# A change to a kernel

A Trainium2 kernel in Tile. Each change is traced through the code before it is run; then its result is given, and at the end why.

## The inputs

From the reference program:

~~~python
D_MODEL = 1024
BATCH = 1
SEQ = 2048
DEPTH = 1
CHUNK = 64
D_MIX = D_MODEL
D_A = D_MIX // 2
D_B = D_MIX - D_A
A_HEADS = 4
A_BLOCK = 128
A_HEAD_DIM = D_A // A_HEADS
B_HEADS = 4
B_DK = D_B // 2
B_DV = D_B
B_HEAD_K = B_DK // B_HEADS
B_HEAD_V = B_DV // B_HEADS
B_GATE_RANK = 16
B_GATE_TAU = 16.0
D_FF = 4 * D_MODEL
D_IN = 2 * D_A + 2 * B_DK + 2 * B_DV + B_GATE_RANK
EPS = 1e-6
kernel_name = "hybrid_gmlp_gla_sqrelu_sandwich"
_drawn_inputs = setup_inputs
def setup_inputs(seed: int = 0) -> dict:
    key = jax.random.key(seed)
    ks = jax.random.split(key, 20)
    n = jax.random.normal
    def gain(k, d):
        return 1.0 + 0.05 * n(k, (DEPTH, d), jnp.float32)
    return {
        "x": n(ks[0], (BATCH, SEQ, D_MODEL), jnp.float32),
        "pre_mix_g": gain(ks[1], D_MODEL),
        "w_in": n(ks[2], (DEPTH, D_MODEL, D_IN), jnp.float32) * D_MODEL ** -0.5,
        "gmlp_ln_g": gain(ks[3], D_A),
        "gmlp_ln_b": 0.02 * n(ks[4], (DEPTH, D_A), jnp.float32),
        "gmlp_ws": n(ks[5], (DEPTH, A_HEADS, A_BLOCK, A_BLOCK), jnp.float32) * A_BLOCK ** -0.5,
        "gmlp_bs": 1.0 + 0.1 * n(ks[6], (DEPTH, A_HEADS, A_BLOCK), jnp.float32),
        "gmlp_out_g": gain(ks[7], D_A),
        "gla_gate_w": n(ks[8], (DEPTH, B_GATE_RANK, B_DK), jnp.float32) * B_GATE_RANK ** -0.5,
        "gla_gate_b": 0.5 * n(ks[9], (DEPTH, B_DK), jnp.float32),
        "gla_out_g": gain(ks[10], B_DV),
        "w_out": n(ks[11], (DEPTH, D_MIX, D_MODEL), jnp.float32) * D_MIX ** -0.5,
        "post_mix_g": gain(ks[12], D_MODEL),
        "pre_ff_g": gain(ks[13], D_MODEL),
        "w_ff1": n(ks[14], (DEPTH, D_MODEL, D_FF), jnp.float32) * D_MODEL ** -0.5,
        "w_ff2": n(ks[15], (DEPTH, D_FF, D_MODEL), jnp.float32) * D_FF ** -0.5,
        "post_ff_g": gain(ks[16], D_MODEL),
    }
def setup_inputs(seed=0):
    import zlib
    import numpy as np
    out = dict(_drawn_inputs(seed))
    spreads = {}
    factors = {'gmlp_ln_g': 10.357,
     'gmlp_ln_b': 25.083,
     'gla_out_g': 2.869,
     'gmlp_bs': 3.854,
     'gmlp_out_g': 2.971}
    for name, (base, spread) in spreads.items():
        noise = np.random.default_rng([zlib.crc32(name.encode()), seed]).standard_normal(out[name].shape)
        drawn = base * np.exp(spread * noise) if base else spread * noise
        out[name] = __import__('jax').numpy.asarray(drawn.astype(out[name].dtype))
    for name, factor in factors.items():
        out[name] = (out[name] * factor).astype(out[name].dtype)
    return out
~~~

## The kernel

This version passes the check below.

~~~python
from contextlib import ExitStack
import numpy as np
import concourse.bass as bass
import concourse.tile as tile
from concourse import mybir
from concourse._compat import with_exitstack
F32 = mybir.dt.float32
F32R = mybir.dt.float32r
U32 = mybir.dt.uint32
AF = mybir.ActivationFunctionType
ALU = mybir.AluOpType
PSUM = bass.MemoryType.PSUM
DRAM = bass.MemoryType.DRAM
P = 128
D = 1024
S = 2048
KT = D // P
DFF = 4 * D
EPS = 1e-6
TB = 512
NB = S // TB
TPB = TB // P
NT = S // P
HALF = 1024
NH = S // HALF
TPH = HALF // P
FG = 4
NBIG = 40
NW = 6
NG = DFF // (P * FG)
GROUPS = {
    "vb": [(1536, 512)],
    "q": [(1024, 256), (2560, 16)],
    "k": [(1280, 256)],
    "g": [(2048, 512)],
    "v": [(512, 512)],
    "u": [(0, 512)],
}
def run_together(main, jobs, width=2, rate=1):
    active = []
    turn = 0
    for todo in main:
        for _ in range(rate if todo is None else todo):
            while len(active) < width and jobs:
                active.append(jobs.pop(0)())
            if not active:
                break
            turn %= len(active)
            if next(active[turn], "end") == "end":
                active.pop(turn)
            else:
                turn += 1
@with_exitstack
def trunk(
    ctx: ExitStack, tc, x, xt, pre_mix_g, w_in, ln_g, ln_b, wst, bst, out_g, gate_w, gate_b,
    w_out, post_mix_g, pre_ff_g, w1, w2, post_ff_g, tri, sel, mask, ident_in, out,
):
    nc = tc.nc
    v, a, pe, pool, dma = nc.vector, nc.scalar, nc.tensor, nc.gpsimd, nc.sync
    ctx.enter_context(tc.manual_schedule(engines={mybir.EngineType.PE}))
    cst = ctx.enter_context(tc.tile_pool(name="cst", bufs=1))
    big = ctx.enter_context(tc.tile_pool(name="big", bufs=NBIG))
    dram = ctx.enter_context(tc.tile_pool(name="dram", bufs=1, space=DRAM))
    ps = ctx.enter_context(tc.tile_pool(name="ps", bufs=4, space=PSUM))
    outp = ctx.enter_context(ExitStack())
    wp = outp.enter_context(tc.tile_pool(name="wp", bufs=1, reuse_waits="tile"))
    mixp = ctx.enter_context(ExitStack())
    mix = mixp.enter_context(tc.tile_pool(name="mix", bufs=1, side="right", reuse_waits="tile"))
    h_d = [dram.tile([P, D], F32, name=f"h_d{i}") for i in range(NT)]
    ht_d = [dram.tile([P, KT, TB], F32, name=f"ht_d{b}") for b in range(NB)]
    mhalf = cst.tile([P, 4], F32, name="mhalf")
    v.memset(mhalf, -0.5)
    gpre = cst.tile([P, KT], F32, name="gpre")
    dma.dma_start(gpre, pre_mix_g)
    ident = cst.tile([P, P], F32, name="ident")
    outg = cst.tile([P, KT], F32, name="outg")
    fgt = cst.tile([P, KT], F32, name="fgt")
    def slot(name, dt=F32):
        return big.tile([P, 512], dt, name=name, tag="big")
    def split_lo(out_lo, src, hi):
        v.tensor_tensor(out_lo, src, hi.bitcast(F32), ALU.subtract)
    def mm3(ps, ahi, alo, bhi, blo, start, stop):
        pe.matmul(ps, ahi, blo, start=start, stop=False)
        pe.matmul(ps, ahi, bhi, start=False, stop=False)
        pe.matmul(ps, alo, bhi, start=False, stop=stop)
    def bank(name, tag="mx"):
        return ps.tile([P, 512], F32, name=name, tag=tag)
    def rsqrt(small, ss, n, scale, name):
        r = small.tile([P, n], F32, name=f"rs_{name}", tag="rs", bufs=6)
        v.tensor_scalar(r, ss, scale, EPS, ALU.mult, ALU.add)
        pool.tensor_tensor(r, r, mhalf[:, :n], ALU.pow)
        return r
    lng = mix.tile([P, 512], F32, name="lng")
    lnb = mix.tile([P, 512], F32, name="lnb")
    gw = mix.tile([16, 256], F32, name="gw")
    gb = mix.tile([P, 256], F32, name="gb")
    wt = mix.tile([P, 512], F32, name="wt")
    bs = mix.tile([P, 4], F32, name="bs")
    msk = mix.tile([P, P], U32, name="msk")
    trif = mix.tile([P, 260], F32, name="trif")
    trir = mix.tile([P, 260], F32R, name="trir")
    stm = [mix.tile([P, 512], F32, name=f"stm{i}") for i in range(2)]
    qtm = [mix.tile([P, 512], F32, name=f"qtm{i}") for i in range(2)]
    pg = wp.tile([P, D], F32, name="pg")
    def consts():
        dma.dma_start(ident, ident_in)
        dma.dma_start(gw, gate_w)
        dma.dma_start(gb, gate_b.partition_broadcast(P))
        dma.dma_start(msk, mask)
        dma.dma_start(trif[:, 0:256], tri)
        dma.dma_start(trif[:, 256:258], sel)
        dma.dma_start(lng, ln_g.partition_broadcast(P))
        dma.dma_start(lnb, ln_b.partition_broadcast(P))
        dma.dma_start(wt, wst)
        dma.dma_start(bs, bst)
        dma.dma_start(outg, out_g)
        dma.dma_start(fgt, pre_ff_g)
        dma.dma_start(pg, post_mix_g.partition_broadcast(P))
        v.tensor_copy(trir[:, 0:258], trif[:, 0:258])
        v.memset(wt.rearrange("p (h i) -> p h i", h=4)[64:P, :, 0:64], 0.0)
        for s in stm + qtm:
            v.memset(s, 0.0)
    def stage(name):
        return wp.tile([P, 512], F32, name=name, tag="ws", bufs=4)
    def load_y(b, k):
        xs = stage(f"xt_{b}_{k}")
        dma.dma_start(xs, xt[k * P:(k + 1) * P, b * TB:(b + 1) * TB])
        hi, lo = slot(f"yh_{b}_{k}", F32R), slot(f"yl_{b}_{k}", F32R)
        a.activation(hi, xs, AF.Copy, scale=gpre[:, k:k + 1])
        v.scalar_tensor_tensor(lo, xs, gpre[:, k:k + 1], hi.bitcast(F32), ALU.mult, ALU.subtract)
        return hi, lo
    def load_w(name, src, cols, k, gain=None):
        st = stage(f"ws_{name}_{k}")
        at = 0
        for c0, c in cols:
            dma.dma_start(st[:, at:at + c], src[k * P:(k + 1) * P, c0:c0 + c])
            at += c
        hi = wp.tile([P, 512], F32R, name=f"wh_{name}_{k}", tag="wh", bufs=NW)
        lo = wp.tile([P, 512], F32R, name=f"wl_{name}_{k}", tag="wl", bufs=NW)
        hi, lo, st = hi[:, :at], lo[:, :at], st[:, :at]
        if gain is None:
            a.copy(hi, st)
            split_lo(lo, st, hi)
        else:
            a.activation(hi, st, AF.Copy, scale=gain)
            v.scalar_tensor_tensor(lo, st, gain, hi.bitcast(F32), ALU.mult, ALU.subtract)
        return hi, lo
    def product(name, ks, lhs, rhs, evac, todo=None):
        pss = None
        for k in ks:
            wh, wl = rhs(k)
            lh = [lhs(k, t) for t in range(TPB)]
            if pss is None:
                pss = [bank(f"pp_{name}_{t}", "mm") for t in range(TPB)]
            for t in range(TPB):
                mm3(pss[t][:, :wh.shape[-1]], *lh[t], wh, wl, k == ks[0], k == ks[-1])
            if k == ks[-1]:
                for t in range(TPB):
                    evac(t, pss[t][:, :wh.shape[-1]])
            yield todo
    def stats_x(b):
        ss = mix.tile([P, TPB], F32, name=f"ssx{b}", tag="ssx", bufs=2)
        for t in range(TPB):
            xr = wp.tile([P, D], F32, name=f"xr_{b}_{t}", tag="xr", bufs=2)
            i = b * TPB + t
            dma.dma_start(xr, x[i * P:(i + 1) * P, :])
            a.activation(xr, xr, AF.Square, accum_out=ss[:, t:t + 1])
        r = mix.tile([P, TPB], F32, name=f"rx{b}", tag="rx", bufs=2)
        v.tensor_scalar(r, ss, 1.0 / D, EPS, ALU.mult, ALU.add)
        pool.tensor_tensor(r, r, mhalf[:, :TPB], ALU.pow)
        return r
    z = {}
    ab = {}
    state = None
    def put(i, src, part):
        pt = bank(f"pt{i}_{part}")
        for k in range(4):
            pe.transpose(pt[:, k * P:(k + 1) * P], src[:, k * P:(k + 1) * P], ident)
        hi, lo = slot(f"abh{i}_{part}", F32R), slot(f"abl{i}_{part}", F32R)
        a.copy(hi, pt)
        split_lo(lo, pt, hi)
        ab[i, part] = (hi, lo)
    def gla(i):
        nonlocal state
        qlr, kk, vb, sg = z.pop(("q", i)), z.pop(("k", i)), z.pop(("vb", i)), z.pop(("g", i))
        p0 = bank(f"lt{i}")
        pe.transpose(p0[0:16, 0:P], qlr[:, 256:272], ident)
        lrt = mix.tile([16, P], F32, name=f"lrt{i}", tag="lrt", bufs=2)
        v.tensor_copy(lrt, p0[0:16, 0:P])
        yield
        p1 = bank(f"gt{i}")
        pe.matmul(p1[:, 0:256], lrt, gw, start=True, stop=True)
        xs = mix.tile([P, 256], F32, name=f"xs{i}", tag="xs", bufs=2)
        v.tensor_tensor(xs, p1[:, 0:256], gb, ALU.add)
        e = mix.tile([P, 256], F32, name=f"e{i}", tag="e", bufs=2)
        a.activation(e, xs, AF.Abs)
        a.activation(e, e, AF.Exp, scale=-1.0)
        a.activation(e, e, AF.Ln, bias=1.0)
        v.scalar_tensor_tensor(xs, xs, 0.0, e, ALU.min, ALU.subtract)
        lah = mix.tile([P, 256], F32R, name=f"lah{i}", tag="lah", bufs=2)
        lal = mix.tile([P, 256], F32R, name=f"lal{i}", tag="lal", bufs=2)
        v.tensor_copy(lah, xs)
        split_lo(lal, xs, lah)
        yield
        p2 = bank(f"cm{i}")
        for n, m in ((0, 0), (256, P)):
            pe.matmul(p2[:, n:n + 256], trir[:, m:m + P], lal, start=True, stop=False)
            pe.matmul(p2[:, n:n + 256], trir[:, m:m + P], lah, start=False, stop=True)
        p3 = bank(f"dc{i}")
        for hf in range(2):
            sl = slice(hf * P, (hf + 1) * P)
            pe.matmul(p3[:, 2 * hf:2 * hf + 2], lal[:, sl], trir[:, 256:258], start=True, stop=False)
            pe.matmul(p3[:, 2 * hf:2 * hf + 2], lah[:, sl], trir[:, 256:258], start=False, stop=True)
        e1 = mix.tile([P, 256], F32, name=f"e1_{i}", tag="e1", bufs=1)
        e2 = mix.tile([P, 256], F32, name=f"e2_{i}", tag="e2", bufs=1)
        e3 = mix.tile([P, 256], F32, name=f"e3_{i}", tag="e3", bufs=1)
        dec = mix.tile([P, 4], F32, name=f"dec{i}", tag="dec", bufs=3)
        a.activation(e1, p2[:, 0:256], AF.Exp)
        a.activation(e2, p2[:, 0:256], AF.Exp, scale=-1.0)
        a.activation(e3, p2[:, 256:512], AF.Exp)
        a.activation(dec, p3[:, 0:4], AF.Exp)
        qe = mix.tile([P, 256], F32, name=f"qe{i}", tag="qe", bufs=2)
        ke = mix.tile([P, 256], F32, name=f"ke{i}", tag="ke", bufs=2)
        kd = mix.tile([P, 256], F32, name=f"kd{i}", tag="kd", bufs=2)
        v.scalar_tensor_tensor(qe, qlr[:, 0:256], 0.125, e1, ALU.mult, ALU.mult)
        v.tensor_tensor(ke, kk, e2, ALU.mult)
        pool.tensor_tensor(kd, kk, e3, ALU.mult)
        yield
        p4 = bank(f"qk{i}")
        for n in range(2):
            pe.transpose(p4[:, n * P:(n + 1) * P], qe[:, n * P:(n + 1) * P], ident)
            pe.transpose(p4[:, 256 + n * P:256 + (n + 1) * P], ke[:, n * P:(n + 1) * P], ident)
        kt = mix.tile([P, 256], F32, name=f"kt{i}", tag="kt", bufs=2)
        a.copy(kt, p4[:, 256:512])
        qt = qtm[i % 2]
        qv = qt.rearrange("p (f h i) -> p f h i", f=2, h=2)
        pv = p4[:, 0:256].rearrange("p (f i) -> p f i", f=2)
        a.copy(qv[0:64, :, 0, :], pv[0:64])
        v.tensor_copy(qv[64:P, :, 1, :], pv[64:P])
        yield
        p5 = bank(f"sc{i}")
        for hf in range(2):
            sl = slice(hf * 256, (hf + 1) * 256)
            pe.matmul(p5[:, sl], kt[:, hf * P:(hf + 1) * P], qt[:, sl], start=True, stop=True)
        sm = stm[i % 2]
        v.copy_predicated(
            sm.rearrange("p (h i) -> p h i", h=4), msk.unsqueeze(1).broadcast_to([P, 4, P]),
            p5.rearrange("p (h i) -> p h i", h=4),
        )
        before = state
        if before is not None:
            sp = mix.tile([P, 256], F32, name=f"sp{i}", tag="sp", bufs=2)
            for hf in range(2):
                v.tensor_scalar(sp[:, hf * P:(hf + 1) * P], before[:, hf * P:(hf + 1) * P],
                                dec[:, 2 * hf:2 * hf + 1], None, ALU.mult)
        if i < NT - 1:
            p7 = bank(f"up{i}")
            for h in range(4):
                p0h, hf = (h % 2) * 64, h // 2
                pe.matmul(p7[p0h:p0h + 64, hf * P:(hf + 1) * P], kd[:, h * 64:(h + 1) * 64],
                          vb[:, h * P:(h + 1) * P], start=True, stop=True)
            state = mix.tile([P, 256], F32, name=f"st{i}", tag="st", bufs=2)
            for hf in range(2):
                sl = slice(hf * P, (hf + 1) * P)
                if before is None:
                    v.tensor_copy(state[:, sl], p7[:, sl])
                else:
                    v.scalar_tensor_tensor(state[:, sl], before[:, sl], dec[:, 2 * hf + 1:2 * hf + 2],
                                           p7[:, sl], ALU.mult, ALU.add)
        yield
        p6 = bank(f"o{i}")
        for h in range(4):
            hs, hf = slice(h * P, (h + 1) * P), h // 2
            pe.matmul(p6[:, hs], sm[:, hs], vb[:, hs], start=True, stop=before is None)
            if before is not None:
                pe.matmul(p6[:, hs], qt[:, hs], sp[:, hf * P:(hf + 1) * P], start=False, stop=True)
        ss = mix.tile([P, 4], F32, name=f"sso{i}", tag="sso", bufs=2)
        for h in range(4):
            a.activation(jk(i, h), p6[:, h * P:(h + 1) * P], AF.Square,
                         accum_out=ss[:, h:h + 1])
        r = rsqrt(mix, ss, 4, 1.0 / P, f"o{i}")
        for h in range(4):
            hs = slice(h * P, (h + 1) * P)
            v.scalar_tensor_tensor(sg[:, hs], p6[:, hs], r[:, h:h + 1], sg[:, hs], ALU.mult, ALU.mult)
        yield
        put(i, sg, 1)
    def jk(i, h):
        return mix.tile([P, P], F32, name=f"jo{i}_{h}", tag="jo", bufs=1)
    def gmlp(i):
        u, vv = z.pop(("u", i)), z.pop(("v", i))
        st = mix.tile([P, 6], F32, name=f"bn{i}", tag="bn", bufs=2)
        v.bn_stats(st, vv)
        mv = mix.tile([P, 2], F32, name=f"mv{i}", tag="mv", bufs=2)
        v.bn_aggr(mv, st)
        r = rsqrt(mix, mv[:, 1:2], 1, 1.0, f"v{i}")
        v.scalar_tensor_tensor(vv, vv, mv[:, 0:1], lng, ALU.subtract, ALU.mult)
        v.scalar_tensor_tensor(vv, vv, r, lnb, ALU.mult, ALU.add)
        yield
        p0 = bank(f"mixd{i}")
        for h in range(4):
            hs = slice(h * P, (h + 1) * P)
            pe.matmul(p0[:, hs], wt[:, hs], vv[:, hs], start=True, stop=True)
        for h in range(4):
            hs = slice(h * P, (h + 1) * P)
            v.scalar_tensor_tensor(u[:, hs], p0[:, hs], bs[:, h:h + 1], u[:, hs], ALU.add, ALU.mult)
        ss = mix.tile([P, 1], F32, name=f"ssa{i}", tag="ssa", bufs=2)
        a.activation(vv, u, AF.Square, accum_out=ss)
        r = rsqrt(mix, ss, 1, 1.0 / 512, f"a{i}")
        v.tensor_scalar(u, u, r, None, ALU.mult)
        yield
        put(i, u, 0)
    mm_out = {}
    def out_evac(b, hf):
        def go(t, pst):
            i = b * TPB + t
            if hf == 0:
                h = wp.tile([P, D], F32, name=f"h{i}", tag="h", bufs=4)
                ss = wp.tile([P, 2], F32, name=f"ssm{i}", tag="ssm", bufs=5)
                mm_out[i] = (h, ss)
            h, ss = mm_out[i]
            cs = slice(hf * 512, (hf + 1) * 512)
            a.activation(h[:, cs], pst, AF.Square, accum_out=ss[:, hf:hf + 1])
            v.tensor_tensor(h[:, cs], pst, pg[:, cs], ALU.mult)
        return go
    def hpost(i):
        b, t = i // TPB, i % TPB
        h, ss = mm_out.pop(i)
        xr = wp.tile([P, D], F32, name=f"xq{i}", tag="xr", bufs=2)
        dma.dma_start(xr, x[i * P:(i + 1) * P, :])
        v.tensor_tensor(ss[:, 0:1], ss[:, 0:1], ss[:, 1:2], ALU.add)
        r = rsqrt(wp, ss[:, 0:1], 1, 1.0 / D, f"m{i}")
        v.scalar_tensor_tensor(h, h, r, xr, ALU.mult, ALU.add)
        dma.dma_start(h_d[i], h)
        a.activation(xr, h, AF.Square, accum_out=ss[:, 1:2])
        r = rsqrt(wp, ss[:, 1:2], 1, 1.0 / D, f"h{i}")
        a.activation(xr, h, AF.Copy, scale=r)
        yield
        for hf in range(2):
            pt = bank(f"ht{i}_{hf}")
            for k in range(4):
                c = hf * 512 + k * P
                pe.transpose(pt[:, k * P:(k + 1) * P], xr[:, c:c + P], ident)
            hs = wp.tile([P, 512], F32, name=f"hts{i}_{hf}", tag="hts", bufs=2)
            v.tensor_tensor(
                hs.rearrange("p (k t) -> p k t", k=4), pt.rearrange("p (k t) -> p k t", k=4),
                fgt[:, hf * 4:hf * 4 + 4].unsqueeze(2).broadcast_to([P, 4, P]), ALU.mult,
            )
            dma.dma_start(ht_d[b][:, hf * 4:hf * 4 + 4, t * P:(t + 1) * P],
                          hs.rearrange("p (k t) -> p k t", k=4))
            if hf == 0:
                yield
    def row(t):
        return slice(t * P, (t + 1) * P)
    def out_proj(b, todo=None):
        for hf in range(2):
            yield from product(
                f"o{b}_{hf}", [4, 5, 6, 7, 0, 1, 2, 3],
                lambda k, t: tuple(z_[:, row(k % 4)] for z_ in ab[b * TPB + t, k // 4]),
                lambda k: load_w(f"o{b}_{hf}", w_out, [(hf * 512, 512)], k, outg[:, k:k + 1]),
                out_evac(b, hf), todo,
            )
    jobs = []
    def stream():
        for b in range(NB):
            ys = {}
            rx = None
            def y(k, t, b=b, ys=ys):
                if k not in ys:
                    ys[k] = load_y(b, k)
                return tuple(z_[:, row(t)] for z_ in ys[k])
            def keep(key, func):
                def go(t, pst):
                    i = b * TPB + t
                    if key in "qk":
                        zt = mix.tile([P, pst.shape[-1]], F32, name=f"z{key}_{i}", tag=f"z{key}", bufs=4)
                    else:
                        zt = slot(f"z{key}_{i}")
                    if func is None:
                        v.tensor_scalar(zt, pst, rx[:, t:t + 1], None, ALU.mult)
                    else:
                        a.activation(zt, pst, func, scale=rx[:, t:t + 1])
                    z[key, i] = zt
                return go
            def group(g, func):
                return product(f"{b}_{g}", range(KT), y,
                               lambda k: load_w(f"{b}_{g}", w_in, GROUPS[g], k), keep(g, func))
            def first():
                nonlocal rx
                if b > 0:
                    rx = stats_x(b)
                for k, todo in enumerate(group("g", AF.Silu)):
                    yield todo
                    if b == 0 and k == KT - 2:
                        rx = stats_x(b)
            yield from first()
            if b == 0:
                consts()
            yield from group("vb", AF.Copy)
            yield from group("q", None)
            yield from group("k", None)
            jobs.extend([lambda i=b * TPB + t: gla(i) for t in range(TPB)])
            if b > 0:
                yield from out_proj(b - 1)
                after = [lambda i=(b - 1) * TPB + t: hpost(i) for t in range(TPB)]
                if b < NB - 1:
                    jobs.extend(after)
            yield from group("v", AF.Gelu_apprx_tanh)
            yield from group("u", AF.Gelu_apprx_tanh)
            new = [lambda i=b * TPB + t: gmlp(i) for t in range(TPB)]
            jobs.extend(new)
            if b == NB - 1:
                jobs.extend(after)
        yield from out_proj(NB - 1, 4)
        yield 99
    run_together(stream(), jobs)
    mixp.close()
    outp_jobs = [lambda i=(NB - 1) * TPB + t: hpost(i) for t in range(TPB)]
    for j in outp_jobs:
        for _ in j():
            pass
    outp.close()
    f = ctx.enter_context(tc.tile_pool(name="f", bufs=1, side="right", reuse_waits="tile"))
    f2 = ctx.enter_context(tc.tile_pool(name="f2", bufs=1, reuse_waits="tile"))
    pfg = f2.tile([P, D], F32, name="pfg")
    dma.dma_start(pfg, post_ff_g.partition_broadcast(P))
    for half in range(NH):
        ht = {}
        def load_ht(j, k):
            st = slot(f"hs{half}_{j}_{k}")
            dma.dma_start(st, ht_d[half * 2 + j][:, k, :])
            hi, lo = slot(f"hth{half}_{j}_{k}", F32R), slot(f"htl{half}_{j}_{k}", F32R)
            a.copy(hi, st)
            split_lo(lo, st, hi)
            ht[j, k] = (hi, lo)
        acc = [None] * TPH
        for g in range(NG):
            fs, w2s = [], []
            for n in range(FG):
                c = g * FG + n
                st = f.tile([P, D], F32, name=f"w1s{half}_{c}", tag="stage", bufs=2)
                dma.dma_start(st, w1[c])
                w1h = f.tile([P, D], F32R, name=f"w1h{half}_{c}", tag="w1h", bufs=2)
                w1l = f.tile([P, D], F32R, name=f"w1l{half}_{c}", tag="w1l", bufs=2)
                a.copy(w1h, st)
                split_lo(w1l, st, w1h)
                fh = f.tile([P, HALF], F32R, name=f"fh{half}_{c}", tag="fh", bufs=FG)
                fl = f.tile([P, HALF], F32R, name=f"fl{half}_{c}", tag="fl", bufs=FG)
                for j in range(2):
                    pf = bank(f"pf{half}_{c}_{j}", "mm")
                    for k in range(KT):
                        if (j, k) not in ht:
                            load_ht(j, k)
                        sl = slice(k * P, (k + 1) * P)
                        mm3(pf, w1h[:, sl], w1l[:, sl], *ht[j, k], k == 0, k == KT - 1)
                    rl = slot(f"rl{half}_{c}_{j}")
                    js = slice(j * TB, (j + 1) * TB)
                    a.activation(rl, pf, AF.Relu)
                    a.activation(fh[:, js], rl, AF.Square)
                    v.scalar_tensor_tensor(rl, pf, 0.0, rl, ALU.max, ALU.mult)
                    split_lo(fl[:, js], rl, fh[:, js])
                fs.append((fh, fl))
            for n in range(FG):
                c = g * FG + n
                st = f.tile([P, D], F32, name=f"w2s{half}_{c}", tag="stage", bufs=2)
                dma.dma_start(st, w2[c * P:(c + 1) * P, :])
                w2h = f2.tile([P, D], F32R, name=f"w2h{half}_{c}", tag="w2h", bufs=FG)
                w2l = f2.tile([P, D], F32R, name=f"w2l{half}_{c}", tag="w2l", bufs=FG)
                a.copy(w2h, st)
                split_lo(w2l, st, w2h)
                w2s.append((w2h, w2l))
            for t in range(TPH):
                i = half * TPH + t
                last = g == NG - 1
                if g == 0:
                    acc[t] = f2.tile([P, D], F32, name=f"acc{half}_{t}", tag="acc", bufs=TPH)
                if last:
                    hr = [slot(f"hr{i}_{hf}") for hf in range(2)]
                    for hf in range(2):
                        dma.dma_start(hr[hf], h_d[i][:, hf * 512:(hf + 1) * 512])
                    ss = f2.tile([P, 2], F32, name=f"ssf{i}", tag="ssf", bufs=2)
                for hf in range(2):
                    cs = slice(hf * 512, (hf + 1) * 512)
                    po = bank(f"po{half}_{g}_{t}_{hf}")
                    for n in range(FG):
                        mm3(po, fs[n][0][:, row(t)], fs[n][1][:, row(t)], w2s[n][0][:, cs], w2s[n][1][:, cs],
                            n == 0, n == FG - 1)
                    if g == 0:
                        a.copy(acc[t][:, cs], po)
                    else:
                        v.tensor_tensor(acc[t][:, cs], acc[t][:, cs], po, ALU.add)
                    if last:
                        jf = slot(f"jf{i}_{hf}")
                        a.activation(jf, acc[t][:, cs], AF.Square, accum_out=ss[:, hf:hf + 1])
                        v.tensor_tensor(acc[t][:, cs], acc[t][:, cs], pfg[:, cs], ALU.mult)
                if last:
                    v.tensor_tensor(ss[:, 0:1], ss[:, 0:1], ss[:, 1:2], ALU.add)
                    r = rsqrt(f2, ss[:, 0:1], 1, 1.0 / D, f"f{i}")
                    for hf in range(2):
                        cs = slice(hf * 512, (hf + 1) * 512)
                        v.scalar_tensor_tensor(hr[hf], acc[t][:, cs], r, hr[hf], ALU.mult, ALU.add)
                        dma.dma_start(out[i * P:(i + 1) * P, cs], hr[hf])
def _constants():
    tau = 16.0
    j, i = np.arange(P)[:, None], np.arange(P)[None, :]
    mid = 64
    tri = np.zeros((P, 256), np.float32)
    tri[:, :P] = np.where((i >= mid) & (j >= mid) & (j <= i), 1 / tau, 0) - np.where(
        (i < mid) & (j > i) & (j < mid), 1 / tau, 0
    )
    tri[:, P:] = np.where(j > i, 1 / tau, 0)
    sel = np.zeros((P, 2), np.float32)
    sel[:mid, 0] = 1 / tau
    sel[:, 1] = 1 / tau
    mask = (j <= i).astype(np.uint32)
    return tri, sel, mask, np.eye(P, dtype=np.float32)
def kernel(x, pre_mix_g, w_in, gmlp_ln_g, gmlp_ln_b, gmlp_ws, gmlp_bs, gmlp_out_g, gla_gate_w, gla_gate_b,
           gla_out_g, w_out, post_mix_g, pre_ff_g, w_ff1, w_ff2, post_ff_g):
    import concourse.bacc as bacc
    from concourse.bass_utils import run_bass_kernel_spmd
    def c(z):
        return np.ascontiguousarray(z)
    x2 = c(np.asarray(x)[0])
    tri, sel, mask, ident = _constants()
    ins = {
        "x": x2,
        "xt": c(x2.T),
        "pre_mix_g": c(np.asarray(pre_mix_g)[0].reshape(KT, P).T),
        "w_in": c(np.asarray(w_in)[0]),
        "ln_g": c(np.asarray(gmlp_ln_g)[0]),
        "ln_b": c(np.asarray(gmlp_ln_b)[0]),
        "wst": c(np.asarray(gmlp_ws)[0].transpose(2, 0, 1).reshape(P, 512)),
        "bst": c(np.asarray(gmlp_bs)[0].T),
        "out_g": c(np.concatenate([np.asarray(gmlp_out_g)[0], np.asarray(gla_out_g)[0]]).reshape(KT, P).T),
        "gate_w": c(np.asarray(gla_gate_w)[0]),
        "gate_b": c(np.asarray(gla_gate_b)[0]),
        "w_out": c(np.asarray(w_out)[0]),
        "post_mix_g": c(np.asarray(post_mix_g)[0]),
        "pre_ff_g": c(np.asarray(pre_ff_g)[0].reshape(KT, P).T),
        "w1": c(np.asarray(w_ff1)[0].reshape(KT, P, DFF // P, P).transpose(2, 1, 0, 3).reshape(DFF // P, P, D)),
        "w2": c(np.asarray(w_ff2)[0]),
        "post_ff_g": c(np.asarray(post_ff_g)[0]),
        "tri": tri,
        "sel": sel,
        "mask": mask,
        "ident": ident,
    }
    nc = bacc.Bacc("TRN2", target_bir_lowering=False, num_devices=1)
    aps = [nc.dram_tensor(f"in_{n}", z.shape, mybir.dt.from_np(z.dtype), kind="ExternalInput").ap()
           for n, z in ins.items()]
    out = nc.dram_tensor("out_0", (S, D), F32, kind="ExternalOutput").ap()
    with tile.TileContext(nc) as tc:
        trunk(tc, *aps, out)
    r = run_bass_kernel_spmd(nc, [{f"in_{n}": z for n, z in ins.items()}], core_ids=[0])
    return r.results[0]["out_0"].reshape(1, S, D)
~~~

## The check

Each version is built for the chip and then run in the instruction-level simulator with its race detector on. The run must end, and the outputs must be finite and agree with the reference within bounds. A version can fail by a data race, a semaphore race, a deadlock, NaN or inf, wrong values, a read of memory that it has not written, or a refusal by the build. The simulator fills memory that was never written with NaN and refuses most reads of bytes that still belong to an earlier tile. Tile gives a tile its slot at its first write; tiles of one tag take their slots in the order in which the code first writes them, while other ready work may be reordered; a deadlock over slots is found when the kernel is built.

## Change 1, to the kernel above

~~~diff
--- before.py
+++ after.py
@@ -25,7 +25,7 @@
 NH = S // HALF
 TPH = HALF // P
 FG = 4
-NBIG = 40
+NBIG = 36
 NW = 6
 NG = DFF // (P * FG)
 GROUPS = {
@@ -36,20 +36,38 @@
     "v": [(512, 512)],
     "u": [(0, 512)],
 }
-def run_together(main, jobs, width=2, rate=1):
-    active = []
-    turn = 0
-    for todo in main:
-        for _ in range(rate if todo is None else todo):
-            while len(active) < width and jobs:
-                active.append(jobs.pop(0)())
-            if not active:
+class Jobs:
+    def __init__(self):
+        self.queue = []
+        self.active = []
+        self.now = 0
+    def add(self, *jobs):
+        self.queue.extend(jobs)
+    def step(self):
+        for j, (fn, most) in enumerate(self.queue):
+            if len(self.active) >= 4:
                 break
-            turn %= len(active)
-            if next(active[turn], "end") == "end":
-                active.pop(turn)
-            else:
-                turn += 1
+            if sum(x[0] == most for x in self.active) < most:
+                self.active.append([most, fn(), 0])
+                self.queue.pop(j)
+                break
+        for x in self.active:
+            if x[2] <= self.now:
+                wait = next(x[1], None)
+                if wait is None:
+                    self.active.remove(x)
+                else:
+                    x[2] = self.now + wait
+                return True
+        return False
+    def tick(self, steps=1):
+        self.now += 1
+        for _ in range(steps):
+            self.step()
+    def drain(self):
+        while self.queue or self.active:
+            if not self.step():
+                self.now += 1
 @with_exitstack
 def trunk(
     ctx: ExitStack, tc, x, xt, pre_mix_g, w_in, ln_g, ln_b, wst, bst, out_g, gate_w, gate_b,
@@ -59,7 +77,7 @@
     v, a, pe, pool, dma = nc.vector, nc.scalar, nc.tensor, nc.gpsimd, nc.sync
     ctx.enter_context(tc.manual_schedule(engines={mybir.EngineType.PE}))
     cst = ctx.enter_context(tc.tile_pool(name="cst", bufs=1))
-    big = ctx.enter_context(tc.tile_pool(name="big", bufs=NBIG))
+    big = ctx.enter_context(tc.tile_pool(name="big", bufs=1))
     dram = ctx.enter_context(tc.tile_pool(name="dram", bufs=1, space=DRAM))
     ps = ctx.enter_context(tc.tile_pool(name="ps", bufs=4, space=PSUM))
     outp = ctx.enter_context(ExitStack())
@@ -75,8 +93,8 @@
     ident = cst.tile([P, P], F32, name="ident")
     outg = cst.tile([P, KT], F32, name="outg")
     fgt = cst.tile([P, KT], F32, name="fgt")
-    def slot(name, dt=F32):
-        return big.tile([P, 512], dt, name=name, tag="big")
+    def slot(name, dt=F32, tag="big"):
+        return big.tile([P, 512], dt, name=name, tag=tag, bufs=4 if tag == "four" else NBIG)
     def split_lo(out_lo, src, hi):
         v.tensor_tensor(out_lo, src, hi.bitcast(F32), ALU.subtract)
     def mm3(ps, ahi, alo, bhi, blo, start, stop):
@@ -145,9 +163,11 @@
             a.activation(hi, st, AF.Copy, scale=gain)
             v.scalar_tensor_tensor(lo, st, gain, hi.bitcast(F32), ALU.mult, ALU.subtract)
         return hi, lo
-    def product(name, ks, lhs, rhs, evac, todo=None):
+    def product(name, ks, lhs, rhs, evac, steps=1, before_k=None):
         pss = None
         for k in ks:
+            if before_k and k in before_k:
+                before_k[k]()
             wh, wl = rhs(k)
             lh = [lhs(k, t) for t in range(TPB)]
             if pss is None:
@@ -157,11 +177,11 @@
             if k == ks[-1]:
                 for t in range(TPB):
                     evac(t, pss[t][:, :wh.shape[-1]])
-            yield todo
+            jobs.tick(steps)
     def stats_x(b):
         ss = mix.tile([P, TPB], F32, name=f"ssx{b}", tag="ssx", bufs=2)
         for t in range(TPB):
-            xr = wp.tile([P, D], F32, name=f"xr_{b}_{t}", tag="xr", bufs=2)
+            xr = wp.tile([P, D], F32, name=f"xr_{b}_{t}", tag="xr", bufs=3)
             i = b * TPB + t
             dma.dma_start(xr, x[i * P:(i + 1) * P, :])
             a.activation(xr, xr, AF.Square, accum_out=ss[:, t:t + 1])
@@ -169,6 +189,7 @@
         v.tensor_scalar(r, ss, 1.0 / D, EPS, ALU.mult, ALU.add)
         pool.tensor_tensor(r, r, mhalf[:, :TPB], ALU.pow)
         return r
+    jobs = Jobs()
     z = {}
     ab = {}
     state = None
@@ -187,7 +208,7 @@
         pe.transpose(p0[0:16, 0:P], qlr[:, 256:272], ident)
         lrt = mix.tile([16, P], F32, name=f"lrt{i}", tag="lrt", bufs=2)
         v.tensor_copy(lrt, p0[0:16, 0:P])
-        yield
+        yield 1
         p1 = bank(f"gt{i}")
         pe.matmul(p1[:, 0:256], lrt, gw, start=True, stop=True)
         xs = mix.tile([P, 256], F32, name=f"xs{i}", tag="xs", bufs=2)
@@ -201,7 +222,7 @@
         lal = mix.tile([P, 256], F32R, name=f"lal{i}", tag="lal", bufs=2)
         v.tensor_copy(lah, xs)
         split_lo(lal, xs, lah)
-        yield
+        yield 3
         p2 = bank(f"cm{i}")
         for n, m in ((0, 0), (256, P)):
             pe.matmul(p2[:, n:n + 256], trir[:, m:m + P], lal, start=True, stop=False)
@@ -225,7 +246,7 @@
         v.scalar_tensor_tensor(qe, qlr[:, 0:256], 0.125, e1, ALU.mult, ALU.mult)
         v.tensor_tensor(ke, kk, e2, ALU.mult)
         pool.tensor_tensor(kd, kk, e3, ALU.mult)
-        yield
+        yield 2
         p4 = bank(f"qk{i}")
         for n in range(2):
             pe.transpose(p4[:, n * P:(n + 1) * P], qe[:, n * P:(n + 1) * P], ident)
@@ -237,7 +258,7 @@
         pv = p4[:, 0:256].rearrange("p (f i) -> p f i", f=2)
         a.copy(qv[0:64, :, 0, :], pv[0:64])
         v.tensor_copy(qv[64:P, :, 1, :], pv[64:P])
-        yield
+        yield 1
         p5 = bank(f"sc{i}")
         for hf in range(2):
             sl = slice(hf * 256, (hf + 1) * 256)
@@ -267,7 +288,7 @@
                 else:
                     v.scalar_tensor_tensor(state[:, sl], before[:, sl], dec[:, 2 * hf + 1:2 * hf + 2],
                                            p7[:, sl], ALU.mult, ALU.add)
-        yield
+        yield 2
         p6 = bank(f"o{i}")
         for h in range(4):
             hs, hf = slice(h * P, (h + 1) * P), h // 2
@@ -282,7 +303,7 @@
         for h in range(4):
             hs = slice(h * P, (h + 1) * P)
             v.scalar_tensor_tensor(sg[:, hs], p6[:, hs], r[:, h:h + 1], sg[:, hs], ALU.mult, ALU.mult)
-        yield
+        yield 2
         put(i, sg, 1)
     def jk(i, h):
         return mix.tile([P, P], F32, name=f"jo{i}_{h}", tag="jo", bufs=1)
@@ -295,7 +316,7 @@
         r = rsqrt(mix, mv[:, 1:2], 1, 1.0, f"v{i}")
         v.scalar_tensor_tensor(vv, vv, mv[:, 0:1], lng, ALU.subtract, ALU.mult)
         v.scalar_tensor_tensor(vv, vv, r, lnb, ALU.mult, ALU.add)
-        yield
+        yield 2
         p0 = bank(f"mixd{i}")
         for h in range(4):
             hs = slice(h * P, (h + 1) * P)
@@ -307,8 +328,12 @@
         a.activation(vv, u, AF.Square, accum_out=ss)
         r = rsqrt(mix, ss, 1, 1.0 / 512, f"a{i}")
         v.tensor_scalar(u, u, r, None, ALU.mult)
-        yield
+        yield 2
         put(i, u, 0)
+    def flush():
+        while any((i, 0) not in ab for i in range(NT - TPB, NT)):
+            if not jobs.step():
+                jobs.now += 1
     mm_out = {}
     def out_evac(b, hf):
         def go(t, pst):
@@ -325,7 +350,7 @@
     def hpost(i):
         b, t = i // TPB, i % TPB
         h, ss = mm_out.pop(i)
-        xr = wp.tile([P, D], F32, name=f"xq{i}", tag="xr", bufs=2)
+        xr = wp.tile([P, D], F32, name=f"xq{i}", tag="xr", bufs=3)
         dma.dma_start(xr, x[i * P:(i + 1) * P, :])
         v.tensor_tensor(ss[:, 0:1], ss[:, 0:1], ss[:, 1:2], ALU.add)
         r = rsqrt(wp, ss[:, 0:1], 1, 1.0 / D, f"m{i}")
@@ -334,7 +359,7 @@
         a.activation(xr, h, AF.Square, accum_out=ss[:, 1:2])
         r = rsqrt(wp, ss[:, 1:2], 1, 1.0 / D, f"h{i}")
         a.activation(xr, h, AF.Copy, scale=r)
-        yield
+        yield 3
         for hf in range(2):
             pt = bank(f"ht{i}_{hf}")
             for k in range(4):
@@ -348,81 +373,60 @@
             dma.dma_start(ht_d[b][:, hf * 4:hf * 4 + 4, t * P:(t + 1) * P],
                           hs.rearrange("p (k t) -> p k t", k=4))
             if hf == 0:
-                yield
+                yield 1
     def row(t):
         return slice(t * P, (t + 1) * P)
-    def out_proj(b, todo=None):
+    def out_proj(b, steps=1):
         for hf in range(2):
-            yield from product(
+            product(
                 f"o{b}_{hf}", [4, 5, 6, 7, 0, 1, 2, 3],
                 lambda k, t: tuple(z_[:, row(k % 4)] for z_ in ab[b * TPB + t, k // 4]),
                 lambda k: load_w(f"o{b}_{hf}", w_out, [(hf * 512, 512)], k, outg[:, k:k + 1]),
-                out_evac(b, hf), todo,
+                out_evac(b, hf), steps, {0: flush} if steps > 1 and hf == 0 else None,
             )
-    jobs = []
-    def stream():
-        for b in range(NB):
-            ys = {}
-            rx = None
-            def y(k, t, b=b, ys=ys):
-                if k not in ys:
-                    ys[k] = load_y(b, k)
-                return tuple(z_[:, row(t)] for z_ in ys[k])
-            def keep(key, func):
-                def go(t, pst):
-                    i = b * TPB + t
-                    if key in "qk":
-                        zt = mix.tile([P, pst.shape[-1]], F32, name=f"z{key}_{i}", tag=f"z{key}", bufs=4)
-                    else:
-                        zt = slot(f"z{key}_{i}")
-                    if func is None:
-                        v.tensor_scalar(zt, pst, rx[:, t:t + 1], None, ALU.mult)
-                    else:
-                        a.activation(zt, pst, func, scale=rx[:, t:t + 1])
-                    z[key, i] = zt
-                return go
-            def group(g, func):
-                return product(f"{b}_{g}", range(KT), y,
-                               lambda k: load_w(f"{b}_{g}", w_in, GROUPS[g], k), keep(g, func))
-            def first():
-                nonlocal rx
-                if b > 0:
-                    rx = stats_x(b)
-                for k, todo in enumerate(group("g", AF.Silu)):
-                    yield todo
-                    if b == 0 and k == KT - 2:
-                        rx = stats_x(b)
-            yield from first()
-            if b == 0:
-                consts()
-            yield from group("vb", AF.Copy)
-            yield from group("q", None)
-            yield from group("k", None)
-            jobs.extend([lambda i=b * TPB + t: gla(i) for t in range(TPB)])
-            if b > 0:
-                yield from out_proj(b - 1)
-                after = [lambda i=(b - 1) * TPB + t: hpost(i) for t in range(TPB)]
-                if b < NB - 1:
-                    jobs.extend(after)
-            yield from group("v", AF.Gelu_apprx_tanh)
-            yield from group("u", AF.Gelu_apprx_tanh)
-            new = [lambda i=b * TPB + t: gmlp(i) for t in range(TPB)]
-            jobs.extend(new)
-            if b == NB - 1:
-                jobs.extend(after)
-        yield from out_proj(NB - 1, 4)
-        yield 99
-    run_together(stream(), jobs)
+    for b in range(NB):
+        ys = {}
+        def y(k, t):
+            if k not in ys:
+                ys[k] = load_y(b, k)
+            return tuple(z_[:, row(t)] for z_ in ys[k])
+        def keep(key, func):
+            def go(t, pst):
+                i = b * TPB + t
+                if key in "qk":
+                    zt = mix.tile([P, pst.shape[-1]], F32, name=f"z{key}_{i}", tag=f"z{key}", bufs=4)
+                else:
+                    zt = slot(f"z{key}_{i}", tag="four" if key == "g" else "big")
+                if func is None:
+                    v.tensor_scalar(zt, pst, rx[:, t:t + 1], None, ALU.mult)
+                else:
+                    a.activation(zt, pst, func, scale=rx[:, t:t + 1])
+                z[key, i] = zt
+            return go
+        def group(g, func):
+            product(f"{b}_{g}", range(KT), y, lambda k: load_w(f"{b}_{g}", w_in, GROUPS[g], k), keep(g, func))
+        tiles = range(b * TPB, (b + 1) * TPB)
+        rx = stats_x(b)
+        group("g", AF.Silu)
+        if b == 0:
+            consts()
+        group("vb", AF.Copy)
+        group("q", None)
+        group("k", None)
+        jobs.add(*((lambda i=i: gla(i), 2) for i in tiles))
+        if b > 0:
+            out_proj(b - 1)
+            post = [(lambda i=i - TPB: hpost(i), 3) for i in tiles]
+            if b < NB - 1:
+                jobs.add(*post)
+        group("v", AF.Gelu_apprx_tanh)
+        group("u", AF.Gelu_apprx_tanh)
+        jobs.add(*((lambda i=i: gmlp(i), 4) for i in tiles))
+    jobs.add(*post)
+    out_proj(NB - 1, 4)
     mixp.close()
-    outp_jobs = [lambda i=(NB - 1) * TPB + t: hpost(i) for t in range(TPB)]
-    for j in outp_jobs:
-        for _ in j():
-            pass
-    outp.close()
+    jobs.add(*((lambda i=i: hpost(i), 3) for i in tiles))
     f = ctx.enter_context(tc.tile_pool(name="f", bufs=1, side="right", reuse_waits="tile"))
-    f2 = ctx.enter_context(tc.tile_pool(name="f2", bufs=1, reuse_waits="tile"))
-    pfg = f2.tile([P, D], F32, name="pfg")
-    dma.dma_start(pfg, post_ff_g.partition_broadcast(P))
     for half in range(NH):
         ht = {}
         def load_ht(j, k):
@@ -458,7 +462,14 @@
                     a.activation(fh[:, js], rl, AF.Square)
                     v.scalar_tensor_tensor(rl, pf, 0.0, rl, ALU.max, ALU.mult)
                     split_lo(fl[:, js], rl, fh[:, js])
+                    jobs.tick(2)
                 fs.append((fh, fl))
+            if half == 0 and g == 0:
+                jobs.drain()
+                outp.close()
+                f2 = ctx.enter_context(tc.tile_pool(name="f2", bufs=1, reuse_waits="tile"))
+                pfg = f2.tile([P, D], F32, name="pfg")
+                dma.dma_start(pfg, post_ff_g.partition_broadcast(P))
             for n in range(FG):
                 c = g * FG + n
                 st = f.tile([P, D], F32, name=f"w2s{half}_{c}", tag="stage", bufs=2)
@@ -474,7 +485,7 @@
                 if g == 0:
                     acc[t] = f2.tile([P, D], F32, name=f"acc{half}_{t}", tag="acc", bufs=TPH)
                 if last:
-                    hr = [slot(f"hr{i}_{hf}") for hf in range(2)]
+                    hr = [slot(f"hr{i}_{hf}", tag="four") for hf in range(2)]
                     for hf in range(2):
                         dma.dma_start(hr[hf], h_d[i][:, hf * 512:(hf + 1) * 512])
                     ss = f2.tile([P, 2], F32, name=f"ssf{i}", tag="ssf", bufs=2)
~~~

### Trace

1. The hunks, in order.
 - `NBIG` 40 to 36: tag "big".
 - `run_together` becomes class `Jobs`, a queue with ticks, waits and per-kind caps.
 - Pool `big` gets `bufs=1`; `slot` passes `bufs=4` for tag "four" and 36 for "big".
 - `product` becomes a plain function that calls `jobs.tick(steps)`, with an optional `before_k` hook.
 - Tag "xr" goes from 2 to 3 buffers.
 - The bare `yield`s in `gla`, `gmlp` and `hpost` now carry waits of 1 to 3.
 - `flush` is added, for the last output projection.
 - `stream` is unrolled into a loop over `b`; `stats_x` now always runs before group g; zg tiles move to tag "four".
 - The last `hpost` jobs run inside the FFN; `f` opens while `wp` is open, and `f2` opens after `jobs.drain()`.
 - `hr` moves to tag "four".

2. Space while `f` and `wp` are both open, in bytes per partition.
 - cst: 32+32+512+32+32 = 640. The big pool: 40 × 2048 = 81920.
 - wp: pg 4096, ws 8192, wh 12288, wl 12288, xr 12288, h 16384, hts 4096, ssm 160, rs 192 = 69984.
 - f: stage 8192, w1h 8192, w1l 8192, fh 16384, fl 16384 = 57344.
 - The sum is 209888. The Trainium skill's SBUF page gives about 208 KiB usable, so about 2,900 bytes remain.
 - f2, which replaces wp, is 4096+16384+16384+32768+64+192 = 69888, so it fits where wp stood.

3. Scheduler code. `step` starts at most one job, then advances the first ready job by one segment and returns. Kinds are told apart by `most`: gla 2, hpost 3, gmlp 4. `self.queue.pop(j)` is followed by `break` and `self.active.remove(x)` by `return True`, so no list is iterated after being altered. No yield gives `None`, so `wait is None` means only the end. The scheduler is sound as Python.

4. Closures. `y`, `keep` and `group` read `b`, `ys` and `rx` only while their own iteration runs, since `product` is now eager. `jobs` lambdas bind `i=i`. `tiles` and `post` survive the loop with b = 3 values. `state` is updated by gla in order of `i` only if segment 5 runs in order; the two active glas are advanced oldest first, so the older leads. This closes for the first trips, as the timetable below shows.

5. Does tag "four" have room for group g of block 1? `zt = slot(f"z{key}_{i}", tag="four" if key == "g" else "big")` takes slots 0..3 for zg_0..zg_3 in block 0. Each is last read by `put(i, sg, 1)`, the seventh segment of `gla(i)`, through PE transposes. zg_4..zg_7 are first written by `evac` at the last k of block 1's group g. So the number of puts issued by then must be found.

6. Timetable. Block 0's g, vb, q and k consume ticks 1..32 with no jobs. Then four gla jobs are queued. Ticks 33..40 are group v and 41..48 group u, one step each.
 - 33 gla0 seg 1; 34 gla0 seg 2 (ready 37); 35 gla1 seg 1; 36 gla1 seg 2 (ready 39); 37 gla0 seg 3; 38 nothing.
 - 39 gla0 seg 4; 40 gla0 seg 5; 41 gla1 seg 3; 42 gla0 seg 6; 43 gla1 seg 4; 44 gla0 put.
 - 45 gla2 starts, gla1 seg 5; 46 gla2 seg 1; 47 gla1 seg 6; 48 gla2 seg 2 (ready 51).
 Now four gmlp jobs are queued, and block 1's group g uses ticks 49..56.
 - 49 gmlp0 starts, gla1 put; 50 gla3 starts, gmlp0 seg 1; 51 gmlp1 starts, gla2 seg 3; 52 gmlp0 seg 2.
 - 53 gla2 seg 4; 54 gla2 seg 5; 55 gmlp0's put; 56 gla2 seg 6 (ready 58).
 After tick 56 only gla0 and gla1 have issued their puts. gla2's put comes at tick 58 at the earliest, and gla3 has not issued even its first segment.

7. Cross-check by counting: four glas need 28 segments, and only 16 + 8 = 24 steps exist between the end of block 0's group k and the first matmul of block 1's vb. So at least one zg tile is unread by its put at that point, whatever order the jobs take.

8. Does that stall anything that the puts need? The evac of tile t = 2 is `a.activation(zt, pst, func, scale=rx[:, t:t + 1])` with zt = zg_6. zg_4 and zg_5 can take the slots of zg_0 and zg_1. zg_6 and zg_7 need slots held by zg_2 and zg_3, so they cannot be written and the banks pp_1_g_2 and pp_1_g_3 are not read.

9. Next on PE is group vb of block 1: `pss = [bank(f"pp_{name}_{t}", "mm") for t in range(TPB)]`, followed by k = 0 matmuls for t = 0..3. Tag "mm" has 4 banks (`bufs=4`), all held by the g group until evacuated. pp_1_vb_0 and pp_1_vb_1 can get banks; pp_1_vb_2 needs one still held for zg_6's evac. No other "mm" user could free a bank, because the job banks use tag "mx".

10. Can PE go round the stuck matmul and run gla2's put first? `tc.manual_schedule(engines={mybir.EngineType.PE})` puts PE's order in the hands of the code, and vb's k = 0 matmuls are written before tick 57, hence before gla2's put at 58 and all of gla3. The cycle is: the pp_1_vb_2 matmul waits for the evac into zg_6; that waits for zg_2's slot; that waits for gla2's transposes; those stand behind the pp_1_vb_2 matmul on PE. Reordering ScalarE or VectorE work does not break it.

11. Did the old code have this cycle? There zg sat in "big" with 40 shared slots, so zg_6 could take any free one. At this moment "big" held u and v of block 0, part of vb, the ab tiles written so far and 16 y tiles, so a slot could be free. The separate 4-slot tag removes that slack.

12. Remaining places, briefly. `flush` waits for (i, 0) keys, and gmlp jobs are queued before it, so it ends. ab part 1 for 12..15 must exist before the first k = 4 of the last `out_proj`: glas queued before `out_proj(2)` have 16 + 16 ticks there, shared with hpost jobs only if those are due. It is not pursued, since block 1 is never passed.

13. Weighing. Space fits by about 2,900 bytes and the scheduler code is sound. The slot cycle through tag "four" and the "mm" banks is present on every schedule, at block 1 before any output exists. The forecast is a deadlock, found when the kernel is built.

Verdict before the run: it deadlocks (chance of passing: 4 in 100).

### Result

The version deadlocked.

~~~text
DeadlockException: Deadlock detected!
Tile xr_2_0_3402 (needed by I-3403, InstDMACopy from kernel.py::186) is waiting for a slot of tag 'xr' of pool 'wp' (bufs=3); all of that tag's slots are held by xq0_2934, xq1_3254, xq2_3285.
Tile zg_6_1647 (needed by I-1648, InstActivation from kernel.py::403) is waiting for a slot of tag 'four' of pool 'big' (bufs=4); all of that tag's slots are held by zg_2_331, zg_3_333, zg_4_1643, zg_5_1645.
Tile wh_1_vb_6_1858 (needed by I-1860, InstTensorCopy from kernel.py::160) is waiting for a slot of tag 'wh' of pool 'wp' (bufs=6); all of that tag's slots are held by wh_1_vb_0_1678, wh_1_vb_1_1704, wh_1_vb_2_1731, wh_1_vb_3_1762, wh_1_vb_4_1789, wh_1_vb_5_1816.
Tile ws_1_q_2_1990 (needed by I-1991, InstDMACopy from kernel.py::154) is waiting for a slot of tag 'ws' of pool 'wp' (bufs=4); all of that tag's slots are held by ws_1_q_0_1924, ws_1_q_1_1962, ws_1_vb_6_1856, ws_1_vb_7_1889.
Tile pp_1_vb_2_1684 (needed by I-1692, InstMatmult from kernel.py::101) is waiting for a slot of tag 'mm' of pool 'ps' (bufs=4); all of that tag's slots are held by pp_1_g_2_1371, pp_1_g_3_1372, pp_1_vb_0_1682, pp_1_vb_1_1683.
If the tiles on a line above must be live at the same time, raise bufs= for their tag or give some of them another tag.
  line 562, in kernel: with tile.TileContext(nc) as tc:
~~~

## Trying a fix

Steps 6 to 10 found this: zg_6 waits behind zg_2 in tag four, and pp_1_vb_2 behind pp_1_g_2 in mm. Block 0's jobs must be issued before group g's evacuation. Likewise h_15 needs hpost(11) before out_proj(3)'s first evacuation, so flush must empty mm_out.

~~~diff
--- before.py
+++ after.py
@@ -332,5 +332,5 @@
         put(i, u, 0)
     def flush():
-        while any((i, 0) not in ab for i in range(NT - TPB, NT)):
+        while mm_out or any((i, 0) not in ab for i in range(NT - TPB, NT)):
             if not jobs.step():
                 jobs.now += 1
@@ -405,5 +405,6 @@
             return go
         def group(g, func):
-            product(f"{b}_{g}", range(KT), y, lambda k: load_w(f"{b}_{g}", w_in, GROUPS[g], k), keep(g, func))
+            product(f"{b}_{g}", range(KT), y, lambda k: load_w(f"{b}_{g}", w_in, GROUPS[g], k), keep(g, func),
+                    before_k={KT - 1: jobs.drain} if b > 0 and g == "g" else None)
         tiles = range(b * TPB, (b + 1) * TPB)
         rx = stats_x(b)
~~~

Every put, and every hpost transpose that frees an xr slot, now precedes group g's evacuation on PE. Space is unchanged. Tag big peaks at 16 y, 16 ab and 4 vb, exactly 36; a new block's first put comes at the twelfth tick of out_proj, after the part 1 operands were last read. Alone, four glas end at tick 31 of 32 before out_proj(3). The thin margins are the remaining risk. Chance of passing: 85 in 100.

The patched version passed the check.

The run confirms that the patched version builds and its outputs agree; it was not run on a chip. "Block 0's jobs must be issued" is too wide: zg_6 and zg_7 need only the puts of gla2 and gla3. `jobs.drain` cures the cycle but orders more than that cycle needs, giving up the overlap of gmlp and hpost with later products. Waiting for the `(i, 1)` keys of `ab` would be narrower, but nothing here shows that it would also be enough for tag "xr". The `mm_out` hunk was not tested alone and is not proven.

## Why change 1 failed

The rule is that a slot is held until its last reader has run, and PE runs its work in code order, so those readers that PE runs must be written before any PE work that depends on the slot's next tile. It comes from `manual_schedule` and the message. Before the change, zg shared 40 slots with the rest of tag "big", so a new zg tile was not tied to an old zg's last read.

On a chip. The build stops while the instructions are being ordered, so no program exists and nothing reaches a chip.

The trace in hindsight. The forecast was right, by the right cause. Steps 5 to 10 decided it, and they hold. Step 12 gives a wrong reason for stopping, since the Python of `trunk` runs through all blocks before anything is ordered. Its doubt about the `ab` keys is settled for that version by the place of the message: it is raised at `with tile.TileContext(nc) as tc:`, on leaving the context after `trunk` has returned, and a missing key would have stopped `trunk` itself. The trace did not examine tag "xr", which the message also lists. The patched version keeps `stats_x` and `hpost` on its three slots and passed, so the sharing alone does not stall once the jobs are drained; whether it would stall with only the zg cycle removed was not run. The trace also left out the four h slots at the last `out_proj`, which the try guarded; no run showed a fault there.

To carry over. When tiles of a loop get their own tag with exactly one iteration's worth of slots, count the scheduler steps up to the next iteration's writes, and check that every last read of the old tiles that an in-order engine makes is written before that engine's first work that has to wait for the new writes, here the matmuls that need the banks which the evacuations free.
